# Expert token gather and result scatter split into 32-row pieces, with empty pieces skipped by per-tile row counts

A Trainium2 kernel in raw Bass, reviewed for correctness before it was run.

## The reference

~~~python
import math
import jax, jax.numpy as jnp
from jax import lax
import numpy as np
D_MODEL = 1024
BATCH = 1
SEQ = 512
DEPTH = 1
ATTN_HEADS = 8
ATTN_HEAD_DIM = D_MODEL // 16
ATTN_WIDTH = ATTN_HEADS * ATTN_HEAD_DIM
RET_HEADS = 4
RET_HEAD_DIM = D_MODEL // 8
RET_WIDTH = RET_HEADS * RET_HEAD_DIM
MIX_WIDTH = ATTN_WIDTH + RET_WIDTH
N_IN_SLICES = 7
MOBA_BLOCK = 256
MOBA_TOPK = 3
Q_BLOCK = 128
RET_CHUNK = 256
REL_BUCKETS = 32
REL_MAX_DIST = 128
ROPE_BASE = 10000.0
N_GROUPS = 4
EXPERTS_PER_GROUP = 8
N_EXPERTS = N_GROUPS * EXPERTS_PER_GROUP
D_EXPERT = D_MODEL // 2
TOP_K_INNER = 2
ALPHA = (2.0 * DEPTH) ** 0.25
BETA = (8.0 * DEPTH) ** -0.25
LN_EPS = 1e-5
kernel_name = "hymba_moba_retnet_hmoe_deepnorm"
def layer_norm(x, g, b):
    xf = x.astype(jnp.float32)
    mu = jnp.mean(xf, -1, keepdims=True)
    var = jnp.mean(jnp.square(xf - mu), -1, keepdims=True)
    return ((xf - mu) * lax.rsqrt(var + LN_EPS) * g + b).astype(x.dtype)
def rms_norm(x, g):
    xf = x.astype(jnp.float32)
    return (xf * lax.rsqrt(jnp.mean(jnp.square(xf), -1, keepdims=True) + LN_EPS) * g).astype(x.dtype)
def t5_bucket(dist):
    n = jnp.maximum(dist, 0)
    max_exact = REL_BUCKETS // 2
    nf = jnp.maximum(n, 1).astype(jnp.float32)
    large = max_exact + (jnp.log(nf / max_exact) / math.log(REL_MAX_DIST / max_exact)
                         * (REL_BUCKETS - max_exact)).astype(jnp.int32)
    large = jnp.minimum(large, REL_BUCKETS - 1)
    return jnp.where(n < max_exact, n, large)
def rope(t, pos):
    half = t.shape[-1] // 2
    inv = ROPE_BASE ** (-jnp.arange(half, dtype=jnp.float32) / half)
    ang = pos[:, None].astype(jnp.float32) * inv[None, :]
    cos, sin = jnp.cos(ang), jnp.sin(ang)
    tf = t.astype(jnp.float32)
    t1, t2 = tf[..., :half], tf[..., half:]
    return jnp.concatenate([t1 * cos - t2 * sin, t1 * sin + t2 * cos], -1).astype(t.dtype)
def moba_attention(q, k, v, rel_table):
    B, H, S, Dh = q.shape
    L = MOBA_BLOCK
    nb = S // L
    topk = min(MOBA_TOPK, nb)
    scale = Dh ** -0.5
    k_blk = k.reshape(B, H, nb, L, Dh)
    v_blk = v.reshape(B, H, nb, L, Dh)
    k_mean = jnp.mean(k_blk.astype(jnp.float32), axis=3)
    n_chunks = S // Q_BLOCK
    q_chunks = q.reshape(B, H, n_chunks, Q_BLOCK, Dh).transpose(2, 0, 1, 3, 4)
    table_t = rel_table.astype(jnp.float32).T
    head_idx = jnp.arange(H)[None, :, None, None, None]
    gather = jax.vmap(jax.vmap(lambda kb, idx: kb[idx]))
    def one_chunk(args):
        qc, c = args
        q_pos = c * Q_BLOCK + jnp.arange(Q_BLOCK)
        own = (c * Q_BLOCK) // L
        gate = jnp.einsum('bhqd,bhnd->bhqn', qc.astype(jnp.float32), k_mean)
        gate = jnp.where(jnp.arange(nb) < own, gate, -jnp.inf)
        _, sel = lax.top_k(gate, topk)
        sel_valid = sel < own
        k_sel = gather(k_blk, sel)
        v_sel = gather(v_blk, sel)
        s_sel = jnp.einsum('bhqd,bhqtld->bhqtl', qc, k_sel).astype(jnp.float32) * scale
        k_pos_sel = sel[..., None] * L + jnp.arange(L)
        bucket_sel = t5_bucket(q_pos[None, None, :, None, None] - k_pos_sel)
        s_sel = s_sel + table_t[head_idx, bucket_sel]
        s_sel = jnp.where(sel_valid[..., None], s_sel, -jnp.inf)
        start = own * L
        k_own = lax.dynamic_slice_in_dim(k, start, L, axis=2)
        v_own = lax.dynamic_slice_in_dim(v, start, L, axis=2)
        s_own = jnp.einsum('bhqd,bhld->bhql', qc, k_own).astype(jnp.float32) * scale
        dist_own = q_pos[:, None] - (start + jnp.arange(L))[None, :]
        s_own = s_own + table_t[:, t5_bucket(dist_own)][None]
        s_own = jnp.where(dist_own[None, None] >= 0, s_own, -jnp.inf)
        logits = jnp.concatenate([s_sel.reshape(B, H, Q_BLOCK, topk * L), s_own], -1)
        p = jax.nn.softmax(logits, axis=-1)
        p_sel = p[..., :topk * L].reshape(B, H, Q_BLOCK, topk, L).astype(v.dtype)
        p_own = p[..., topk * L:].astype(v.dtype)
        return (jnp.einsum('bhqtl,bhqtld->bhqd', p_sel, v_sel)
                + jnp.einsum('bhql,bhld->bhqd', p_own, v_own))
    out = lax.map(one_chunk, (q_chunks, jnp.arange(n_chunks)))
    return out.transpose(1, 2, 0, 3, 4).reshape(B, H, S, Dh)
def retention_chunkwise(q, k, v):
    B, H, S, Dk = q.shape
    Dv = v.shape[-1]
    C = RET_CHUNK
    n = S // C
    gammas = 1.0 - jnp.exp(jnp.linspace(math.log(1.0 / 32), math.log(1.0 / 512), H, dtype=jnp.float32))
    log_g = jnp.log(gammas)
    idx = jnp.arange(C, dtype=jnp.float32)
    diff = idx[:, None] - idx[None, :]
    decay_inner = jnp.where(diff[None] >= 0, jnp.exp(jnp.maximum(diff, 0.0)[None] * log_g[:, None, None]), 0.0)
    q_decay = jnp.exp((idx[None, :] + 1.0) * log_g[:, None])[None, :, :, None]
    k_decay = jnp.exp((C - 1.0 - idx[None, :]) * log_g[:, None])[None, :, :, None]
    chunk_decay = jnp.exp(C * log_g)[None, :, None, None]
    def to_chunks(t):
        return t.astype(jnp.float32).reshape(B, H, n, C, t.shape[-1]).transpose(2, 0, 1, 3, 4)
    def step(R, xs):
        qi, ki, vi = xs
        s = jnp.einsum('bhqd,bhkd->bhqk', qi, ki) * decay_inner
        inner = jnp.einsum('bhqk,bhkv->bhqv', s, vi)
        cross = jnp.einsum('bhqd,bhdv->bhqv', qi * q_decay, R)
        R = R * chunk_decay + jnp.einsum('bhkd,bhkv->bhdv', ki * k_decay, vi)
        return R, inner + cross
    R0 = jnp.zeros((B, H, Dk, Dv), jnp.float32)
    _, out = lax.scan(step, R0, (to_chunks(q), to_chunks(k), to_chunks(v)))
    return out.transpose(1, 2, 0, 3, 4).reshape(B, H, S, Dv)
def hybrid_mixer(h, w_in, attn_out_gain, rel_table, w_out):
    B, S, _ = h.shape
    proj = jnp.einsum('bsd,de->bse', h, w_in)
    pad = (-S) % MOBA_BLOCK
    proj = jnp.pad(proj, ((0, 0), (0, pad), (0, 0)))
    Sp = S + pad
    aq, ak, av, rq, rk, rv, rg = jnp.split(proj, N_IN_SLICES, axis=-1)
    def heads(t, nh):
        return t.reshape(B, Sp, nh, -1).transpose(0, 2, 1, 3)
    attn = moba_attention(heads(aq, ATTN_HEADS), heads(ak, ATTN_HEADS), heads(av, ATTN_HEADS), rel_table)
    attn = rms_norm(attn.transpose(0, 2, 1, 3).reshape(B, Sp, ATTN_WIDTH), attn_out_gain)
    pos = jnp.arange(Sp)
    rqh = rope(heads(rq, RET_HEADS), pos)
    rkh = rope(heads(rk, RET_HEADS), pos) * (RET_HEAD_DIM ** -0.5)
    ret = retention_chunkwise(rqh, rkh, heads(rv, RET_HEADS))
    mu = jnp.mean(ret, -1, keepdims=True)
    var = jnp.mean(jnp.square(ret - mu), -1, keepdims=True)
    ret = (ret - mu) * lax.rsqrt(var + LN_EPS)
    ret = ret.transpose(0, 2, 1, 3).reshape(B, Sp, RET_WIDTH)
    ret = (jax.nn.silu(rg.astype(jnp.float32)) * ret).astype(h.dtype)
    cat = jnp.concatenate([attn, ret], -1)[:, :S]
    return jnp.einsum('bse,ed->bsd', cat, w_out)
def hierarchical_moe(x2d, w_rg, b_rg, w_re, b_re, w_gu, w_dn):
    T, D = x2d.shape
    g_prob = jax.nn.softmax((x2d @ w_rg).astype(jnp.float32) + b_rg.astype(jnp.float32), axis=-1)
    g_p, g_idx = lax.top_k(g_prob, 1)
    e_logits = ((x2d @ w_re).astype(jnp.float32) + b_re.astype(jnp.float32)).reshape(T, N_GROUPS, EXPERTS_PER_GROUP)
    e_logits = jnp.take_along_axis(e_logits, jnp.broadcast_to(g_idx[:, :, None], (T, 1, EXPERTS_PER_GROUP)), axis=1)[:, 0]
    e_prob = jax.nn.softmax(e_logits, axis=-1)
    e_p, e_idx = lax.top_k(e_prob, TOP_K_INNER)
    e_p = e_p / jnp.sum(e_p, -1, keepdims=True)
    weights = g_p * e_p
    flat_e = (g_idx * EXPERTS_PER_GROUP + e_idx).reshape(-1)
    order = jnp.argsort(flat_e)
    xs = x2d[order // TOP_K_INNER]
    sizes = jnp.bincount(flat_e, length=N_EXPERTS).astype(jnp.int32)
    gu = lax.ragged_dot(xs, w_gu, sizes)
    hid = jax.nn.silu(gu[:, :D_EXPERT]) * gu[:, D_EXPERT:]
    y = lax.ragged_dot(hid, w_dn, sizes)
    y = jnp.zeros_like(y).at[order].set(y).reshape(T, TOP_K_INNER, D)
    return jnp.sum(y * weights[..., None].astype(y.dtype), axis=1)
def setup_inputs(seed: int = 0) -> dict:
    key = jax.random.key(seed)
    ks = jax.random.split(key, 16)
    f32 = jnp.float32
    x = jax.random.normal(ks[0], (BATCH, SEQ, D_MODEL), f32)
    w_in = jax.random.normal(ks[1], (DEPTH, D_MODEL, N_IN_SLICES * ATTN_WIDTH), f32) * D_MODEL ** -0.5
    col = jnp.arange(N_IN_SLICES * ATTN_WIDTH) // ATTN_WIDTH
    v_cols = (col == 2) | (col == 5)
    w_in = w_in * jnp.where(v_cols, BETA, 1.0).astype(f32)
    attn_out_gain = 1.0 + 0.02 * jax.random.normal(ks[2], (DEPTH, ATTN_WIDTH), f32)
    rel_bias_table = 0.5 * jax.random.normal(ks[3], (REL_BUCKETS, ATTN_HEADS), f32)
    w_out = jax.random.normal(ks[4], (DEPTH, MIX_WIDTH, D_MODEL), f32) * MIX_WIDTH ** -0.5 * BETA
    ln1_g = 1.0 + 0.02 * jax.random.normal(ks[5], (DEPTH, D_MODEL), f32)
    ln1_b = 0.02 * jax.random.normal(ks[6], (DEPTH, D_MODEL), f32)
    w_router_group = jax.random.normal(ks[7], (DEPTH, D_MODEL, N_GROUPS), f32) * D_MODEL ** -0.5
    b_router_group = 0.01 * jax.random.normal(ks[8], (DEPTH, N_GROUPS), f32)
    w_router_expert = jax.random.normal(ks[9], (DEPTH, D_MODEL, N_EXPERTS), f32) * D_MODEL ** -0.5
    b_router_expert = 0.01 * jax.random.normal(ks[10], (DEPTH, N_EXPERTS), f32)
    w_gate_up = jax.random.normal(ks[11], (DEPTH, N_EXPERTS, D_MODEL, 2 * D_EXPERT), f32) * D_MODEL ** -0.5 * BETA
    w_down = jax.random.normal(ks[12], (DEPTH, N_EXPERTS, D_EXPERT, D_MODEL), f32) * D_EXPERT ** -0.5 * BETA
    ln2_g = 1.0 + 0.02 * jax.random.normal(ks[13], (DEPTH, D_MODEL), f32)
    ln2_b = 0.02 * jax.random.normal(ks[14], (DEPTH, D_MODEL), f32)
    return {"x": x, "w_in": w_in, "attn_out_gain": attn_out_gain, "rel_bias_table": rel_bias_table,
            "w_out": w_out, "ln1_g": ln1_g, "ln1_b": ln1_b, "w_router_group": w_router_group,
            "b_router_group": b_router_group, "w_router_expert": w_router_expert,
            "b_router_expert": b_router_expert, "w_gate_up": w_gate_up, "w_down": w_down,
            "ln2_g": ln2_g, "ln2_b": ln2_b}
def reference(x, w_in, attn_out_gain, rel_bias_table, w_out, ln1_g, ln1_b, w_router_group,
              b_router_group, w_router_expert, b_router_expert, w_gate_up, w_down, ln2_g, ln2_b):
    B, S, D = x.shape
    h = x
    for l in range(DEPTH):
        mix = hybrid_mixer(h, w_in[l], attn_out_gain[l], rel_bias_table, w_out[l])
        h = layer_norm(ALPHA * h + mix, ln1_g[l], ln1_b[l])
        ffn = hierarchical_moe(h.reshape(B * S, D), w_router_group[l], b_router_group[l],
                               w_router_expert[l], b_router_expert[l], w_gate_up[l], w_down[l]).reshape(B, S, D)
        h = layer_norm(ALPHA * h + ffn, ln2_g[l], ln2_b[l])
    return h
_drawn_inputs = setup_inputs
def setup_inputs(seed=0):
    import zlib
    import numpy as np
    out = dict(_drawn_inputs(seed))
    spreads = {}
    factors = {'attn_out_gain': 23.628,
     'ln1_b': 2.678,
     'b_router_group': 63.271,
     'b_router_expert': 56.269,
     'ln2_g': 7.446,
     'ln2_b': 7.87}
    for name, (base, spread) in spreads.items():
        noise = np.random.default_rng([zlib.crc32(name.encode()), seed]).standard_normal(out[name].shape)
        drawn = base * np.exp(spread * noise) if base else spread * noise
        out[name] = __import__('jax').numpy.asarray(drawn.astype(out[name].dtype))
    for name, factor in factors.items():
        out[name] = (out[name] * factor).astype(out[name].dtype)
    return out
~~~

## The kernel before

This version passed the check below.

Parts that the change does not touch are left out, as marked.

~~~python
import math
from contextlib import ExitStack
import numpy as np
import concourse.bass as bass
from concourse import mybir
F32 = mybir.dt.float32
F32R = mybir.dt.float32r
U32 = mybir.dt.uint32
I32 = mybir.dt.int32
ALU = mybir.AluOpType
ACT = mybir.ActivationFunctionType
AX = mybir.AxisListType.X
P = 128
SEQ, D = 512, 1024
NT = SEQ // P
KC = D // P
HALF = 512
SLICES = 7
HA, DA = 8, 64
HR, DR = 4, 128
BUCKETS, MAX_DIST = 32, 128
NG, EPG = 4, 8
NE = NG * EPG
DE = 512
ALPHA = 2.0 ** 0.25
EPS = 1e-5
NEG = -1e30
IN_UNITS = SLICES * KC // 2
OUT_UNITS = KC
FRONT = IN_UNITS + OUT_UNITS
TU = KC + DE // P
RAW = TU
RAW_FRONT = 6
SPLIT = 4
MAXT = 40
SKIP = 1 << 20
RQ, RK, RV, RG, AQ, AK, AV = 3, 4, 5, 6, 0, 1, 2
ORDER = [RQ, RK, RV, RG, AQ, AK, AV]
LINE = 3 * P
def shape_constants():
    f = np.float32
    half = DR // 2
    inv = f(10000.0) ** (-np.arange(half, dtype=f) / f(half))
    ang = np.arange(SEQ, dtype=f)[:, None] * inv[None, :]
    rope = np.stack([np.cos(ang), np.sin(ang)], 1).astype(f)
    gam = f(1) - np.exp(np.linspace(math.log(1 / 32), math.log(1 / 512), HR).astype(f))
    log_g = np.log(gam).astype(f)
    dist = (np.arange(SEQ)[None, :] - np.arange(P)[:, None])[:, None, :]
    decay = np.where(dist >= 0, np.exp(np.maximum(dist, 0).astype(f) * log_g[None, :, None]), 0)
    decay = (decay * DR ** -0.5).astype(f)
    n = 2 * P - 1 - np.arange(LINE)
    nf = np.maximum(n, 1).astype(f)
    ex = BUCKETS // 2
    large = ex + (np.log(nf / f(ex)) / f(math.log(MAX_DIST / ex)) * f(BUCKETS - ex)).astype(np.int32)
    bucket = np.where(n < ex, np.maximum(n, 0), np.minimum(large, BUCKETS - 1))
    pick = np.zeros((BUCKETS + 1, LINE + P), f)
    pick[bucket, np.arange(LINE)] = 1
    pick[:BUCKETS, :LINE][:, n < 0] = 0
    pick[BUCKETS, :LINE][n < 0] = NEG
    pick[BUCKETS - 1, LINE:] = 1
    r = np.arange(P)
    mats = np.zeros((P, 4 * P + 2 * NE + MAXT + NT), f)
    mats[:, 0:P] = np.eye(P)
    mats[:, P:2 * P] = r[:, None] < r[None, :]
    mats[:, 2 * P:3 * P] = 1
    e = np.arange(NE)
    mats[:NE, 3 * P:3 * P + NE] = e[:, None] < e[None, :]
    mats[:NE, 3 * P + NE:3 * P + 2 * NE] = e[:, None] <= e[None, :]
    mats[:, 3 * P + 2 * NE:-NT - P] = np.arange(MAXT)[None, :]
    mats[:, -NT - P:-NT] = np.eye(P)[::-1]
    mats[:, -NT:] = r[:, None] + P * np.arange(NT)[None, :]
    return {"c_rope": rope, "c_decay": decay, "c_pick": pick, "c_mats": mats}
def layer_kernel(nc, x, w_in, gain, rel, w_out, ln1_g, ln1_b, w_rg, b_rg, w_re, b_re, w_gu, w_dn,
# ... lines 74 to 80 left out
    line_d = nc.dram_tensor("bias_line", (HA, LINE), F32).ap()
    h_d = nc.dram_tensor("h_rows", (SEQ, D), F32).ap()
    list_d = nc.dram_tensor("tile_list", (P * MAXT, 4), U32).ap()
    y_d = nc.dram_tensor("y_rows", (2 * SEQ, D), F32).ap()
    with ExitStack() as ctx:
        def sb(name, shape, dt=F32):
            return ctx.enter_context(nc.sbuf_tensor(name, shape, dt))
        def sem(name):
            return ctx.enter_context(nc.semaphore(name))
        bank = [ctx.enter_context(nc.psum_tensor(f"bank{i}", [P, HALF], F32)) for i in range(8)]
        h_sb = sb("h_sb", [P, NT, D])
        raw = sb("raw", [P, RAW, D])
        w_hi = sb("w_hi", [P, SPLIT, D], F32R)
        w_lo = sb("w_lo", [P, SPLIT, D], F32R)
        act_hi = sb("act_hi", [P, KC, SEQ], F32R)
        act_lo = sb("act_lo", [P, KC, SEQ], F32R)
        mats = sb("mats", [P, 4 * P + 2 * NE + MAXT + NT])
        ident, before, ones = mats[:, 0:P], mats[:, P:2 * P], mats[:, 2 * P:3 * P]
        e_before = mats[0:NE, 3 * P:3 * P + NE]
        e_upto = mats[0:NE, 3 * P + NE:3 * P + 2 * NE]
        iota = mats[:, 3 * P + 2 * NE:3 * P + 2 * NE + MAXT]
        flip = mats[:, 3 * P + 2 * NE + MAXT:3 * P + 2 * NE + MAXT + P]
        token = mats[:, 3 * P + 2 * NE + MAXT + P:]
        qT = sb("qT", [P, 2, HA // 2, SEQ])
        v_sb = sb("v_sb", [P, NT, HALF])
        rT = sb("rT", [P, 2, HR, SEQ])
        rv_sb = sb("rv_sb", [P, NT, HALF])
        cat = sb("cat", [P, NT, D])
        work = sb("work", [P, 4, HALF])
        gain_b = sb("gain_b", [P, HALF])
        small = sb("small", [P, 128])
        rope = raw[:, 11, 0:NT * DR].rearrange("p (i a n) -> p i a n", i=NT, a=2)
        bias_t = raw[:, 6:8, :].rearrange("p a (b n) -> p (a b) n", n=2 * P)
        decay_t = raw[:, 8:10, :].rearrange("p a (b n) -> p (a b) n", n=SEQ)
        pick = raw[0:BUCKETS + 1, 10, 0:LINE + P]
        tab = raw[0:BUCKETS + 1, 10, 512:512 + HA]
        line_s = raw[0:HA, 11, 512:512 + LINE]
        turned_t = raw[:, 10:12, :].rearrange("p a (b n) -> p (a b) n", n=2 * P)
        far = small[:, 0:HA]
        hT = qT[:, :, :, :].rearrange("p a b n -> p (a b) n")
        ln1 = rT[:, 1, :, :].rearrange("p (a b) n -> p a (b n)", a=2)
        ln2 = rT[:, 0, :, :].rearrange("p (a b) n -> p a (b n)", a=2)
        xg = v_sb[:, 0:2, :].rearrange("p a n -> p (a n)")
        y_sb = v_sb[:, 2:4, :].rearrange("p a n -> p (a n)")
        hid = rv_sb[:, 0, :]
        sig = rv_sb[:, 1, :]
        xgT_hi, xgT_lo = act_hi[:, 0:2, :], act_lo[:, 0:2, :]
        hidT_hi, hidT_lo = act_hi[:, 2, :], act_lo[:, 2, :]
        NL = NG + NE
        wr = rv_sb[:, 2, 0:KC * NL].rearrange("p (c n) -> p c n", c=KC)
        br = rv_sb[:, 3, 0:NL]
        room = cat[:, :, :].rearrange("p i n -> p (i n)")
        def by_expert(k):
            return room[:, k * NT * NE:(k + 1) * NT * NE].rearrange("p (i e) -> p i e", i=NT)
        logit = room[:, 0:NT * NL].rearrange("p (i e) -> p i e", i=NT)
        g_prob, g_mask, member, n_tl = by_expert(2), by_expert(3), by_expert(4), by_expert(5)
        ends = room[0:NE, 6 * NT * NE:6 * NT * NE + MAXT]
        e_log, e_prob, pick1, pick2 = by_expert(7), by_expert(8), by_expert(9), by_expert(10)
        rank, tmp_a, tmp_b = by_expert(11), by_expert(12), by_expert(13)
        col = room[:, 14 * NT * NE:15 * NT * NE].rearrange("p (k i) -> p k i", i=NT)
        top = room[:, 15 * NT * NE:15 * NT * NE + 2 * NT * 8].rearrange("p (k i e) -> p k i e", k=2, i=NT)
        topi = room[:, 16 * NT * NE:16 * NT * NE + 2 * NT * 8].bitcast(U32).rearrange(
            "p (k i e) -> p k i e", k=2, i=NT)
        entry = room[:, 17 * NT * NE:17 * NT * NE + 8 * NT].bitcast(U32).rearrange(
            "p (i j w) -> p i j w", i=NT, j=2)
        entry_w = room[:, 17 * NT * NE:17 * NT * NE + 8 * NT].rearrange("p (i j w) -> p i j w", i=NT, j=2)
        place = room[:, 18 * NT * NE:18 * NT * NE + 2 * NT].bitcast(U32).rearrange("p (j i) -> p j i", j=2)
        tiles = room[:, 19 * NT * NE:19 * NT * NE + 4 * MAXT].bitcast(U32).rearrange("p (t w) -> p t w", w=4)
        stats = sb("stats", [P, NT, 2, 6])
        mv = sb("mv", [P, NT, 2])
        tlist = sb("tlist", [1, MAXT + 2], I32)
        g_idx = sb("g_idx", [P, 1], U32)
        s_ent = sb("s_ent", [P, 4], U32)
        x_in, mats_in, pick_in, rope_in, decay_in, bias_in, gain_in, router_in, ln1_in, ln2_in = [
            sem(n) for n in ("x_in", "mats_in", "pick_in", "rope_in", "decay_in", "bias_in",
                             "gain_in", "router_in", "ln1_in", "ln2_in")]
        raw_in = [sem(f"raw_in{i}") for i in range(RAW)]
        hi_done, lo_done, split_used = sem("hi_done"), sem("lo_done"), sem("split_used")
        xT_ps, act_hi_ok, act_lo_ok = sem("xT_ps"), sem("act_hi_ok"), sem("act_lo_ok")
        proj_done, proj_out = sem("proj_done"), sem("proj_out")
        roped, rope_ps, rT_ok = sem("roped"), sem("rope_ps"), sem("rT_ok")
        line_ps, line_ok, line_out, far_ok = sem("line_ps"), sem("line_ok"), sem("line_out"), sem("far_ok")
        rs_ps, rs_ok, ro_ps, ro_ok, r_sqrt = (sem(n) for n in ("rs_ps", "rs_ok", "ro_ps", "ro_ok", "r_sqrt"))
        r_var = sem("r_var")
        sc_ps, max_ok, exp_ok, pT_ps, pT_ok, o_ps, o_ok = (
            sem(n) for n in ("sc_ps", "max_ok", "exp_ok", "pT_ps", "pT_ok", "o_ps", "o_ok"))
        rms_var, rms_sqrt, cat_ok, catT_ps = (sem(n) for n in ("rms_var", "rms_sqrt", "cat_ok", "catT_ps"))
        mix_ps, ln_var, ln_sqrt, h_ok, h_out, hT_ps, hT_ok = (
            sem(n) for n in ("mix_ps", "ln_var", "ln_sqrt", "h_ok", "h_out", "hT_ps", "hT_ok"))
        rl_ps, rl_ok, r_exp, m_ok, rank_ps, nt_ok, tb_ps, le_ok, ent_ok, fill_ok, fill_out, ents_out = (
            sem(n) for n in ("rl_ps", "rl_ok", "r_exp", "m_ok", "rank_ps", "nt_ok", "tb_ps", "le_ok",
                             "ent_ok", "fill_ok", "fill_out", "ents_out"))
        el_ps, tlist_ok, tiles_in, pool_id = sem("el_ps"), sem("tlist_ok"), sem("tiles_in"), sem("pool_id")
        g_idx_ok, xg_in, xg_ps, xg_hi, xg_ok = (sem(n) for n in ("g_idx_ok", "xg_in", "xg_ps", "xg_hi", "xg_ok"))
        gu_ps, sig_ok, hid_ok, hidT_ps, hidT_hi_ok, hidT_ok = (
            sem(n) for n in ("gu_ps", "sig_ok", "hid_ok", "hidT_ps", "hidT_hi_ok", "hidT_ok"))
        y_ps, y_ok, ent_cur, y_out = sem("y_ps"), sem("y_ok"), sem("ent_cur"), sem("y_out")
        xg_zero, g_idx_first = sem("xg_zero"), sem("g_idx_first")
        y_in = [sem(f"y_in{i}") for i in range(2)]
        f_sum, f_var, f_sqrt, f_norm, f_gain, f_ok, out_sem = (
            sem(n) for n in ("f_sum", "f_var", "f_sqrt", "f_norm", "f_gain", "f_ok", "out_sem"))
        dve_seq = sem("dve_seq")
        bias_ps, bias_ok = sem("bias_ps"), sem("bias_ok")
        block = ctx.enter_context(nc.Block())
        def raw_slot(u):
            return u % RAW_FRONT
        def unit_view(ring, slot, u):
            v = ring[:, slot, :]
            return v.rearrange("p (c n) -> p c n", c=2) if u < IN_UNITS else v
        @block.sync
        def _(sp):
            for i in range(NT):
                sp.dma_start(h_sb[:, i, :], x_d[i]).then_inc(x_in, 16)
            for u in range(FRONT):
                if u >= RAW_FRONT:
                    sp.wait_ge(lo_done, u - RAW_FRONT + 1)
                s = raw_slot(u)
                src = win_d[ORDER[u // 4], u % 4] if u < IN_UNITS else wout_d[u - IN_UNITS]
                sp.dma_start(unit_view(raw, s, u), src).then_inc(raw_in[s], 16)
            for c in range(TU):
                if c < RAW_FRONT:
                    sp.wait_ge(lo_done, FRONT - RAW_FRONT + c + 1)
                elif c == RAW_FRONT:
                    sp.wait_ge(max_ok, NT * HA)
                src = gu_d[0, c] if c < KC else dn_d[0, c - KC]
                sp.dma_start(raw[:, c, :], src).then_inc(raw_in[c], 16)
            sp.wait_ge(tlist_ok, 1)
            n_tiles = sp.value_load(tlist[0:1, MAXT:MAXT + 1], min_val=2, max_val=MAXT - 1)
            with sp.Fori(1, n_tiles) as t:
                e = sp.value_load(tlist[0:1, bass.ds(t, 1)], min_val=0, max_val=NE - 1)
                for c in range(TU):
                    sp.wait_ge(lo_done, t * TU + FRONT - TU + c + 1)
                    src = gu_d[bass.ds(e, 1), c] if c < KC else dn_d[bass.ds(e, 1), c - KC]
                    sp.dma_start(raw[:, c, :], src.rearrange("e p n -> (e p) n")).then_inc(raw_in[c], 16)
            sp.wait_ge(y_out, n_tiles * 16)
            y_rows = y_d.rearrange("(i p j) n -> i p (j n)", p=P, j=2)
            for i in range(NT):
                if i >= 2:
                    sp.wait_ge(f_sum, i - 1)
                sp.dma_start(raw[:, 2 * (i % 2):2 * (i % 2) + 2, :].rearrange("p a n -> p (a n)"),
                             y_rows[i]).then_inc(y_in[i % 2], 16)
            for i in range(NT):
                sp.wait_ge(f_ok, i + 1)
                sp.dma_start(out_d[i], h_sb[:, i, :]).then_inc(out_sem, 16)
            sp.wait_ge(out_sem, NT * 16)
        @block.tensor
        def _(pe):
            def passes(o, l_hi, l_lo, r_hi, r_lo, start, stop):
                pe.matmul(o, l_hi, r_hi, start=start, stop=False)
                pe.matmul(o, l_lo, r_hi, start=False, stop=False)
                return pe.matmul(o, l_hi, r_lo, start=False, stop=stop)
            pe.wait_ge(mats_in, 16)
            pe.wait_ge(x_in, NT * 16)
            for c in range(KC):
                if c >= 4:
                    pe.wait_ge(act_lo_ok, c - 3)
                for i in range(NT):
                    mm = pe.transpose(bank[4 + c % 4][:, i * P:(i + 1) * P],
                                      h_sb[:, i, c * P:(c + 1) * P], ident)
                mm.then_inc(xT_ps, 1)
            pe.wait_ge(act_lo_ok, KC)
            pe.wait_ge(pick_in, 32)
            pe.wait_ge(line_ok, 1)
            pe.matmul(bank[4][0:HA, 0:LINE], tab, pick[:, 0:LINE], start=True, stop=True)
            pe.matmul(bank[5][:, 0:HA], pick[:, LINE:LINE + P], tab, start=True, stop=True).then_inc(line_ps, 1)
            def rope_transposes(q, i):
                n = NT * q + i
                pe.wait_ge(roped, n + 1)
# ... lines 249 to 283 left out
            for k in range(4):
                pe.matmul(bank[4 + k][:, :], flip, turned_t[:, 2 * k:2 * k + 2, :], start=True,
                          stop=True).then_inc(bias_ps, 1)
            pe.wait_ge(bias_ok, 4)
            pe.wait_ge(proj_out, 4 * SLICES)
            for h in range(HR):
                for j in range(NT):
                    n = NT * h + j
                    if n >= 2:
                        pe.wait_ge(rs_ok, n - 1)
                    pe.matmul(bank[4 + n % 2][:, 0:SEQ - j * P], rT[:, 1, h, j * P:(j + 1) * P],
                              rT[:, 0, h, j * P:SEQ], start=True, stop=True).then_inc(rs_ps, 1)
                if h >= 2:
                    pe.wait_ge(ro_ok, h - 1)
# ... lines 298 to 306 left out
            def scores(n):
# ... lines 308 to 311 left out
                pe.matmul(bank[4 + n % 2][:, 0:(i + 1) * P], qT[a:a + DA, 0, h // 2, i * P:(i + 1) * P],
                          qT[a:a + DA, 1, h // 2, 0:(i + 1) * P], start=True, stop=True).then_inc(sc_ps, 1)
            def turn(n):
                i = n // HA
# ... lines 316 to 360 left out
                pe.wait_ge(h_ok, i + 1)
                for a in range(2):
                    n = 2 * i + a
                    if n >= 2:
                        pe.wait_ge(hT_ok, n - 1)
                    for c in range(4):
                        mm = pe.transpose(bank[n % 2][:, c * P:(c + 1) * P],
                                          h_sb[:, i, (4 * a + c) * P:(4 * a + c + 1) * P], ident)
                    mm.then_inc(hT_ps, 1)
            pe.wait_ge(router_in, 64)
            for i in range(NT):
                pe.wait_ge(hT_ok, 2 * i + 2)
                for c in range(KC):
                    mm = pe.matmul(bank[2][:, i * NL:(i + 1) * NL], hT[:, c, i * P:(i + 1) * P],
                                   wr[:, c, :], start=(c == 0), stop=(c == KC - 1))
            mm.then_inc(rl_ps, 1)
            pe.wait_ge(m_ok, 1)
            M = member
            for i in range(NT):
                for k in range(i + 1):
                    pe.matmul(bank[3][:, i * NE:(i + 1) * NE], before if k == i else ones, M[:, k, :],
                              start=(k == 0), stop=(k == i))
            for k in range(NT):
                mm = pe.matmul(bank[4][0:NE, 0:P], M[:, k, :], ones, start=(k == 0), stop=(k == NT - 1))
            mm.then_inc(rank_ps, 1)
            pe.wait_ge(nt_ok, 1)
            ntl = n_tl[0:NE].rearrange("p i e -> p (i e)")
            pe.matmul(bank[5][:, 0:NE], ntl, e_before, start=True, stop=True)
            pe.matmul(bank[6][0:NE, 0:P], e_upto, ntl, start=True, stop=True)
            pe.matmul(bank[7][0:1, MAXT:MAXT + 1], ones[0:NE, 0:1], ntl[:, 0:1], start=True,
                      stop=True).then_inc(tb_ps, 1)
            pe.wait_ge(le_ok, 1)
            pe.matmul(bank[7][0:1, 0:MAXT], ones[0:NE, 0:1], ends, start=True, stop=True).then_inc(el_ps, 1)
            def gathered(t):
                pe.wait_ge(xg_in, t * 16 + 16)
                for c in range(KC):
                    mm = pe.transpose(bank[4 + c // 4][:, (c % 4) * P:(c % 4 + 1) * P],
                                      xg[:, c * P:(c + 1) * P], ident)
                mm.then_inc(xg_ps, 1)
            pe.wait_ge(tlist_ok, 1)
            n_tiles = pe.value_load(tlist[0:1, MAXT:MAXT + 1], min_val=2, max_val=MAXT - 1)
            gathered(0)
            with pe.Fori(0, n_tiles) as t:
                pe.wait_ge(xg_ok, t * 2 + 2)
                pe.wait_ge(hid_ok, t * 2)
                for c in range(KC):
                    pe.wait_ge(lo_done, t * TU + FRONT + c + 1)
                    slot = (FRONT + c) % SPLIT
                    cut = slice((c % 4) * P, (c % 4 + 1) * P)
                    for a in range(2):
                        cols = [w[:, slot, :].rearrange("p (g n) -> p g n", g=2)[:, :, a * 256:(a + 1) * 256]
                                for w in (w_hi, w_lo)]
                        o = bank[a][:, :].rearrange("p (g n) -> p g n", g=2)
                        mm = passes(o, xgT_hi[:, c // 4, cut], xgT_lo[:, c // 4, cut],
                                    cols[0], cols[1], c == 0, c == KC - 1)
                        if a == 0 and c == KC - 1:
                            mm.then_inc(gu_ps, 1)
                    mm.then_inc(split_used, 1)
                gathered(t + 1)
                def turn_hidden(a):
                    pe.wait_ge(hid_ok, t * 2 + a + 1)
                    for k in range(2):
                        mm = pe.transpose(bank[6 + a][:, k * P:(k + 1) * P],
                                          hid[:, (2 * a + k) * P:(2 * a + k + 1) * P], ident)
                    mm.then_inc(hidT_ps, 1)
                turn_hidden(0)
                pe.wait_ge(y_ok, t)
                for k in range(4):
# ... lines 429 to 441 left out
        def _(dve):
# ... lines 443 to 495 left out
            for h in range(HR):
                for j in range(NT):
                    n = NT * h + j
                    dve.wait_ge(rs_ps, n + 1)
                    if j == 0 and h:
                        dve.wait_ge(ro_ps, h)
                    dve.tensor_tensor(work[:, j, 0:SEQ - j * P], bank[4 + n % 2][:, 0:SEQ - j * P],
                                      decay_t[:, h, 0:SEQ - j * P], ALU.mult).then_inc(rs_ok, 1)
                dve.wait_ge(ro_ps, h + 1)
                o = bank[6 + h % 2][:, :].rearrange("p (i n) -> p i n", i=NT)
# ... lines 506 to 511 left out
                if h:
                    dve.wait_ge(r_sqrt, h)
                dve.tensor_scalar(small[:, 16:20], mv[:, :, 1], EPS, None, ALU.add).then_inc(r_var, 1)
                dve.wait_ge(r_sqrt, h + 1)
                step(dve.reciprocal(rcol, small[:, 20:24]))
# ... lines 517 to 526 left out
            for n in range(NT * HA + 1):
                if n < NT * HA:
# ... lines 529 to 541 left out
                    dve.tensor_scalar(small[:, 44 + n % 2:45 + n % 2], small[:, 40 + n % 2:41 + n % 2], -1.0,
                                      None, ALU.mult).then_inc(max_ok, 1)
                if n >= HA and n % HA == 0:
                    i = n // HA - 1
# ... lines 546 to 567 left out
            for u in range(IN_UNITS + 4, FRONT):
                split_lo(u)
            def norm_sums(i, done):
                for a in range(2):
                    ins = dve.bn_stats(stats[:, i, a, :], h_sb[:, i, a * HALF:(a + 1) * HALF])
                step(ins)
                step(dve.bn_aggr(mv[:, i, :], stats[:, i, :, :]))
                dve.tensor_scalar(small[:, 100 + i:101 + i], mv[:, i, 1:2], EPS, None, ALU.add).then_inc(done, 1)
            def normed(i, g_b, root, done, n):
                dve.wait_ge(root, i + 1)
                step(dve.reciprocal(small[:, 108 + i:109 + i], small[:, 104 + i:105 + i]))
                step(dve.tensor_scalar(h_sb[:, i, :], h_sb[:, i, :], mv[:, i, 0:1], small[:, 108 + i:109 + i],
                                       ALU.subtract, ALU.mult))
                step(dve.tensor_tensor(h_sb[:, i, :], h_sb[:, i, :], g_b[:, 0, :], ALU.mult))
                dve.tensor_tensor(h_sb[:, i, :], h_sb[:, i, :], g_b[:, 1, :], ALU.add).then_inc(done, 1)
            for i in range(NT):
                if i < NT - 1:
# ... lines 585 to 631 left out
            step(dve.reciprocal(col[:, 7, :], col[:, 6, :]))
            dve.tensor_scalar(tmp_b, g_mask, -1.0, None, ALU.add)
            step(dve.tensor_tensor(e_prob, e_prob, over(col[:, 7, :], NE), ALU.mult))
            step(dve.tensor_tensor(e_prob, e_prob, tmp_b, ALU.add))
# ... lines 636 to 655 left out
            for j in range(2):
                dve.tensor_tensor(entry_w[:, :, j, 2], col[:, 12 + j, :], col[:, 3, :], ALU.mult)
                dve.tensor_copy(entry[:, :, j, 0], token)
                ins = dve.tensor_scalar(entry[:, :, j, 1], token, 2.0, float(j), ALU.mult, ALU.add)
            step(ins)
            dve.wait_ge(rank_ps, 1)
            counts = bank[4][0:NE, 0:P]
            ntl = n_tl[0:NE].rearrange("p i e -> p (i e)")
            step(dve.tensor_scalar(ntl, counts, 0.0, None, ALU.is_gt))
            for k in range(1, NT):
                step(dve.scalar_tensor_tensor(out=ntl, in0=counts, scalar=float(k * P), in1=ntl,
                                              op0=ALU.is_gt, op1=ALU.add))
            dve.tensor_scalar(ntl[0:1, :], ntl[0:1, :], 1.0, None, ALU.max).then_inc(nt_ok, 1)
            step(dve.tensor_copy(rank, bank[3][:, 0:NT * NE].rearrange("p (i e) -> p i e", i=NT)))
            dve.wait_ge(tb_ps, 1)
            step(dve.tensor_copy(small[0:NE, 120:121], bank[6][0:NE, 0:1]))
            dve.tensor_scalar(ends, iota[0:NE, 0:MAXT], small[0:NE, 120:121], None, ALU.is_ge).then_inc(le_ok, 1)
            tb = bank[5][:, 0:NE].unsqueeze(1).to_broadcast([P, NT, NE])
            for j, pk in enumerate((pick1, pick2)):
                dve.tensor_tensor(tmp_a, pk, rank, ALU.mult)
                step(dve.tensor_tensor(tmp_b, pk, tb, ALU.mult))
                dve.tensor_reduce(col[:, 14, :], tmp_a, AX, ALU.add)
                step(dve.tensor_reduce(col[:, 15, :], tmp_b, AX, ALU.add))
                step(dve.tensor_scalar(col[:, 16, :], col[:, 14, :], float(P), None, ALU.is_ge))
                for k in range(2, NT):
                    step(dve.scalar_tensor_tensor(out=col[:, 16, :], in0=col[:, 14, :], scalar=float(k * P),
                                                  in1=col[:, 16, :], op0=ALU.is_ge, op1=ALU.add))
                step(dve.tensor_tensor(col[:, 15, :], col[:, 15, :], col[:, 16, :], ALU.add))
                step(dve.scalar_tensor_tensor(out=col[:, 14, :], in0=col[:, 16, :], scalar=-float(P),
                                              in1=col[:, 14, :], op0=ALU.mult, op1=ALU.add))
                step(dve.scalar_tensor_tensor(out=col[:, 17 + j, :], in0=col[:, 14, :], scalar=float(MAXT),
                                              in1=col[:, 15, :], op0=ALU.mult, op1=ALU.add))
                dve.tensor_copy(place[:, j, :], col[:, 17 + j, :]).then_inc(ent_ok, 1)
            dve.wait_ge(el_ps, 1)
            step(dve.tensor_scalar(tlist[0:1, 0:MAXT], bank[7][0:1, 0:MAXT], float(NE - 1), None, ALU.min))
            dve.tensor_copy(tlist[0:1, MAXT:MAXT + 1], bank[7][0:1, MAXT:MAXT + 1]).then_inc(tlist_ok, 1)
            dve.wait_ge(tlist_ok, 1)
            n_tiles = dve.value_load(tlist[0:1, MAXT:MAXT + 1], min_val=2, max_val=MAXT - 1)
            def tokens_lo(n):
                for a in range(2):
                    dve.wait_ge(xg_hi, n + a + 1)
                    dve.tensor_tensor(xgT_lo[:, a, :], bank[4 + a][:, :], xgT_hi[:, a, :].bitcast(F32),
                                      ALU.subtract).then_inc(xg_ok, 1)
            tokens_lo(0)
            with dve.Fori(0, n_tiles) as t:
                def weights_lo(c):
                    s = (FRONT + c) % SPLIT
                    dve.wait_ge(hi_done, t * TU + FRONT + c + 1)
                    dve.tensor_tensor(w_lo[:, s, :], raw[:, c, :], w_hi[:, s, :].bitcast(F32),
                                      ALU.subtract).then_inc(lo_done, 1)
                def hidden_lo(a):
                    dve.wait_ge(hidT_hi_ok, t * 2 + a + 1)
                    cut = slice(a * 256, (a + 1) * 256)
                    dve.tensor_tensor(hidT_lo[:, cut], bank[6 + a][:, 0:256], hidT_hi[:, cut].bitcast(F32),
                                      ALU.subtract).then_inc(hidT_ok, 1)
                for c in range(TU - 1):
                    weights_lo(c)
                for a in range(2):
                    dve.wait_ge(sig_ok, t * 2 + a + 1)
                    cut = slice(a * 256, (a + 1) * 256)
                    dve.tensor_tensor(hid[:, cut], sig[:, cut], bank[a][:, 256:512],
                                      ALU.mult).then_inc(hid_ok, 1)
                hidden_lo(0)
                weights_lo(TU - 1)
                hidden_lo(1)
                tokens_lo(t * 2 + 2)
            for i in range(NT):
                dve.wait_ge(y_in[i % 2], 16 * (i // 2 + 1))
                yr = raw[:, 2 * (i % 2):2 * (i % 2) + 2, :]
                step(dve.scalar_tensor_tensor(out=h_sb[:, i, :], in0=h_sb[:, i, :], scalar=ALPHA,
                                              in1=yr[:, 0, :], op0=ALU.mult, op1=ALU.add))
                dve.tensor_tensor(h_sb[:, i, :], h_sb[:, i, :], yr[:, 1, :], ALU.add).then_inc(f_sum, 1)
# ... lines 728 to 735 left out
        def _(act):
# ... lines 737 to 783 left out
            act.wait_ge(roped, 2 * NT)
            act.dma_start(turned_t, bass.AP(tensor=line_d.tensor, offset=line_d.offset,
                                            ap=[[1, P], [LINE, HA], [1, 2 * P]])).then_inc(bias_in, 16)
            for k in range(4):
                act.wait_ge(bias_ps, k + 1)
# ... lines 789 to 797 left out
            act.dma_start(br[:, NG:NL], b_re[0].partition_broadcast(P)).then_inc(router_in, 16)
            for to, g, b, done in ((ln1, ln1_g, ln1_b, ln1_in), (ln2, ln2_g, ln2_b, ln2_in)):
                act.dma_start(to[:, 0, :], g[0].partition_broadcast(P)).then_inc(done, 16)
                act.dma_start(to[:, 1, :], b[0].partition_broadcast(P)).then_inc(done, 16)
            def turned_probs(n):
                i = n // HA
# ... lines 804 to 847 left out
            def expert(t):
# ... lines 849 to 868 left out
                hidden_hi(1)
                tokens_hi(None, t + 1)
            def rows_out(n):
                act.wait_ge(split_used, n * TU + FRONT)
                act.wait_ge(ent_cur, n)
                for a in range(2):
                    ins = act.activation(y_sb[:, a * HALF:(a + 1) * HALF], bank[2 + a][:, :], ACT.Copy,
                                         scale=s_ent[:, 2:3].bitcast(F32))
                ins.then_inc(y_ok, 1)
            act.wait_ge(tlist_ok, 1)
            n_tiles = act.value_load(tlist[0:1, MAXT:MAXT + 1], min_val=2, max_val=MAXT - 1)
            tokens_hi(None, 0)
            expert(0)
            with act.Fori(1, n_tiles) as t:
                expert(t)
            rows_out(n_tiles)
            for i in range(NT):
                act.wait_ge(f_var, i + 1)
                act.activation(small[:, 104 + i:105 + i], small[:, 100 + i:101 + i], ACT.Sqrt).then_inc(f_sqrt, 1)
        @block.gpsimd
        def _(pool):
            pool.wait_ge(xT_ps, 2 * KC)
            pool.memset(tiles, SKIP).then_inc(fill_ok, 1)
            pool.memset(xg, 0.0).then_inc(xg_zero, 1)
            pool.wait_ge(fill_ok, 1)
            rows = list_d.rearrange("(p t) w -> p t w", p=P)
            pool.dma_start(rows, tiles).then_inc(fill_out, 16)
            for i in range(NT):
                pool.wait_ge(h_ok, i + 1)
                pool.dma_start(h_d.rearrange("(i p) n -> i p n", p=P)[i], h_sb[:, i, :]).then_inc(h_out, 16)
            pool.wait_ge(fill_out, 16)
            for j in range(2):
                pool.wait_ge(ent_ok, j + 1)
                for i in range(NT):
                    pool.indirect_dma_start(
                        out=list_d, out_offset=bass.IndirectOffsetOnAxis(ap=place[:, j, i:i + 1], axis=0),
                        in_=entry[:, i, j, :], in_offset=None, bounds_check=P * MAXT - 1,
                        oob_is_err=False).then_inc(ents_out, 16)
            pool.wait_ge(ents_out, 2 * NT * 16)
            pool.dma_start(tiles, rows).then_inc(tiles_in, 16)
            pool.wait_ge(tiles_in, 16)
            pool.wait_ge(tlist_ok, 1)
            n_tiles = pool.value_load(tlist[0:1, MAXT:MAXT + 1], min_val=2, max_val=MAXT - 1)
            pool.wait_ge(h_out, NT * 16)
            pool.wait_ge(xg_zero, 1)
            def gather(t, index_ok, count):
                pool.tensor_copy(g_idx[:, :], tiles[:, bass.ds(t, 1), 0]).then_inc(index_ok, 1)
                pool.wait_ge(h_out, NT * 16)
                pool.wait_ge(index_ok, count)
                pool.indirect_dma_start(
                    out=xg, out_offset=None, in_=h_d,
                    in_offset=bass.IndirectOffsetOnAxis(ap=g_idx[:, 0:1], axis=0),
                    bounds_check=SEQ - 1, oob_is_err=False).then_inc(xg_in, 16)
            gather(0, g_idx_first, 1)
            with pool.Fori(0, n_tiles) as t:
                pool.wait_ge(xg_ps, t + 1)
                gather(t + 1, g_idx_ok, t + 1)
                pool.wait_ge(y_out, t * 16)
                pool.tensor_copy(s_ent[:, :], tiles[:, bass.ds(t, 1), :].rearrange("p a w -> p (a w)")
                                 ).then_inc(ent_cur, 1)
                pool.wait_ge(tiles_in, 16)
                pool.wait_ge(ent_cur, t + 1)
                pool.wait_ge(y_ok, t + 1)
                pool.indirect_dma_start(
                    out=y_d, out_offset=bass.IndirectOffsetOnAxis(ap=s_ent[:, 1:2], axis=0),
                    in_=y_sb, in_offset=None, bounds_check=2 * SEQ - 1, oob_is_err=False).then_inc(y_out, 16)
_INS = ["x", "w_in", "attn_out_gain", "rel_bias_table", "w_out", "ln1_g", "ln1_b", "w_router_group",
        "b_router_group", "w_router_expert", "b_router_expert", "w_gate_up", "w_down", "ln2_g", "ln2_b"]
_CONSTS = ["c_rope", "c_decay", "c_pick", "c_mats"]
def kernel(**inputs):
    import numpy as _np
    import concourse.bacc as _bacc
    from concourse import mybir as _mybir
    from concourse.bass_utils import run_bass_kernel_spmd as _run
    nc = _bacc.Bacc("TRN2", target_bir_lowering=False, num_devices=1)
    arrays, args = {}, []
    consts = shape_constants()
    for name in _INS + _CONSTS:
        a = _np.ascontiguousarray(inputs[name] if name in _INS else consts[name])
        arrays[f"in_{name}_dram"] = a
        args.append(nc.dram_tensor(f"in_{name}_dram", a.shape, _mybir.dt.from_np(a.dtype), kind="ExternalInput").ap())
    out = nc.dram_tensor("out_0_dram", (1, SEQ, D), _mybir.dt.float32, kind="ExternalOutput").ap()
    layer_kernel(nc, *args, out)
    r = _run(nc, [arrays], core_ids=[0])
    return r.results[0]["out_0_dram"]
~~~

## The change

Each 128-row expert tile is mostly padding, so the row gather from `h_d` and the scatter into `y_d` are cut into four indirect DMAs of 32 rows, and a piece after the first is issued only if the tile has rows in it. The row count per tile comes from comparing the tile list with `SEQ`, summing over partitions with a ones matmul in bank 7 and storing the result in `rows_of`. A second copy of the list, `pieces`, puts every piece's indices on partitions 0 to 31. A skipped piece is meant to add its 16 to the DMA semaphore through `sem_inc`, so that every tile still adds exactly 64.

~~~diff
--- before.py
+++ after.py
@@ -32,8 +32,10 @@
 RAW = TU
 RAW_FRONT = 6
 SPLIT = 4
 MAXT = 40
+PIECE = 32
+PIECES = P // PIECE
 SKIP = 1 << 20
 RQ, RK, RV, RG, AQ, AK, AV = 3, 4, 5, 6, 0, 1, 2
 ORDER = [RQ, RK, RV, RG, AQ, AK, AV]
 LINE = 3 * P
@@ -147,10 +149,15 @@
         place = room[:, 18 * NT * NE:18 * NT * NE + 2 * NT].bitcast(U32).rearrange("p (j i) -> p j i", j=2)
         tiles = room[:, 19 * NT * NE:19 * NT * NE + 4 * MAXT].bitcast(U32).rearrange("p (t w) -> p t w", w=4)
         stats = sb("stats", [P, NT, 2, 6])
         mv = sb("mv", [P, NT, 2])
+        valid = room[:, 21 * NT * NE:21 * NT * NE + MAXT]
+        pieces = room[0:PIECE, 22 * NT * NE:22 * NT * NE + PIECES * MAXT * 4].bitcast(U32).rearrange(
+            "p (q t w) -> p q t w", q=PIECES, w=4)
         tlist = sb("tlist", [1, MAXT + 2], I32)
-        g_idx = sb("g_idx", [P, 1], U32)
+        rows_of = sb("rows_of", [1, MAXT], I32)
+        g_idx = sb("g_idx", [PIECE, PIECES], U32)
+        s_idx = sb("s_idx", [PIECE, PIECES], U32)
         s_ent = sb("s_ent", [P, 4], U32)
         x_in, mats_in, pick_in, rope_in, decay_in, bias_in, gain_in, router_in, ln1_in, ln2_in = [
             sem(n) for n in ("x_in", "mats_in", "pick_in", "rope_in", "decay_in", "bias_in",
                              "gain_in", "router_in", "ln1_in", "ln2_in")]
@@ -175,12 +182,14 @@
         gu_ps, sig_ok, hid_ok, hidT_ps, hidT_hi_ok, hidT_ok = (
             sem(n) for n in ("gu_ps", "sig_ok", "hid_ok", "hidT_ps", "hidT_hi_ok", "hidT_ok"))
         y_ps, y_ok, ent_cur, y_out = sem("y_ps"), sem("y_ok"), sem("ent_cur"), sem("y_out")
         xg_zero, g_idx_first = sem("xg_zero"), sem("g_idx_first")
+        s_idx_ok = sem("s_idx_ok")
         y_in = [sem(f"y_in{i}") for i in range(2)]
         f_sum, f_var, f_sqrt, f_norm, f_gain, f_ok, out_sem = (
             sem(n) for n in ("f_sum", "f_var", "f_sqrt", "f_norm", "f_gain", "f_ok", "out_sem"))
         dve_seq = sem("dve_seq")
+        valid_ok, valid_ps, rows_ok = sem("valid_ok"), sem("valid_ps"), sem("rows_ok")
         bias_ps, bias_ok = sem("bias_ps"), sem("bias_ok")
         block = ctx.enter_context(nc.Block())
         def raw_slot(u):
             return u % RAW_FRONT
@@ -211,9 +220,9 @@
                 for c in range(TU):
                     sp.wait_ge(lo_done, t * TU + FRONT - TU + c + 1)
                     src = gu_d[bass.ds(e, 1), c] if c < KC else dn_d[bass.ds(e, 1), c - KC]
                     sp.dma_start(raw[:, c, :], src.rearrange("e p n -> (e p) n")).then_inc(raw_in[c], 16)
-            sp.wait_ge(y_out, n_tiles * 16)
+            sp.wait_ge(y_out, n_tiles * (16 * PIECES))
             y_rows = y_d.rearrange("(i p j) n -> i p (j n)", p=P, j=2)
             for i in range(NT):
                 if i >= 2:
                     sp.wait_ge(f_sum, i - 1)
@@ -390,10 +399,12 @@
             pe.matmul(bank[7][0:1, MAXT:MAXT + 1], ones[0:NE, 0:1], ntl[:, 0:1], start=True,
                       stop=True).then_inc(tb_ps, 1)
             pe.wait_ge(le_ok, 1)
             pe.matmul(bank[7][0:1, 0:MAXT], ones[0:NE, 0:1], ends, start=True, stop=True).then_inc(el_ps, 1)
+            pe.wait_ge(valid_ok, 1)
+            pe.matmul(bank[7][0:1, 0:MAXT], ones[:, 0:1], valid, start=True, stop=True).then_inc(valid_ps, 1)
             def gathered(t):
-                pe.wait_ge(xg_in, t * 16 + 16)
+                pe.wait_ge(xg_in, t * 16 * PIECES + 16 * PIECES)
                 for c in range(KC):
                     mm = pe.transpose(bank[4 + c // 4][:, (c % 4) * P:(c % 4 + 1) * P],
                                       xg[:, c * P:(c + 1) * P], ident)
                 mm.then_inc(xg_ps, 1)
@@ -690,8 +701,12 @@
             step(dve.tensor_scalar(tlist[0:1, 0:MAXT], bank[7][0:1, 0:MAXT], float(NE - 1), None, ALU.min))
             dve.tensor_copy(tlist[0:1, MAXT:MAXT + 1], bank[7][0:1, MAXT:MAXT + 1]).then_inc(tlist_ok, 1)
             dve.wait_ge(tlist_ok, 1)
             n_tiles = dve.value_load(tlist[0:1, MAXT:MAXT + 1], min_val=2, max_val=MAXT - 1)
+            dve.wait_ge(tiles_in, 16 * (1 + PIECES))
+            dve.tensor_scalar(valid, tiles[:, :, 0], float(SEQ), None, ALU.is_lt).then_inc(valid_ok, 1)
+            dve.wait_ge(valid_ps, 1)
+            dve.tensor_copy(rows_of[0:1, :], bank[7][0:1, 0:MAXT]).then_inc(rows_ok, 1)
             def tokens_lo(n):
                 for a in range(2):
                     dve.wait_ge(xg_hi, n + a + 1)
                     dve.tensor_tensor(xgT_lo[:, a, :], bank[4 + a][:, :], xgT_hi[:, a, :].bitcast(F32),
@@ -905,34 +920,54 @@
                         in_=entry[:, i, j, :], in_offset=None, bounds_check=P * MAXT - 1,
                         oob_is_err=False).then_inc(ents_out, 16)
             pool.wait_ge(ents_out, 2 * NT * 16)
             pool.dma_start(tiles, rows).then_inc(tiles_in, 16)
-            pool.wait_ge(tiles_in, 16)
-            pool.wait_ge(tlist_ok, 1)
+            for q in range(PIECES):
+                pool.dma_start(pieces[:, q, :, :], list_d.rearrange("(q p t) w -> q p t w", q=PIECES, p=PIECE)[q]
+                               ).then_inc(tiles_in, 16)
+            pool.wait_ge(tiles_in, 16 * (1 + PIECES))
             n_tiles = pool.value_load(tlist[0:1, MAXT:MAXT + 1], min_val=2, max_val=MAXT - 1)
             pool.wait_ge(h_out, NT * 16)
+            pool.wait_ge(rows_ok, 1)
             pool.wait_ge(xg_zero, 1)
+            def for_pieces(n_rows, copy, done):
+                copy(0)
+                for q in range(1, PIECES):
+                    with pool.If(n_rows > q * PIECE):
+                        copy(q)
+                    with pool.Else():
+                        pool.sem_inc(done, 16)
             def gather(t, index_ok, count):
-                pool.tensor_copy(g_idx[:, :], tiles[:, bass.ds(t, 1), 0]).then_inc(index_ok, 1)
+                n_rows = pool.value_load(rows_of[0:1, bass.ds(t, 1)], min_val=0, max_val=P)
+                pool.tensor_copy(g_idx[:, :], pieces[:, :, bass.ds(t, 1), 0].rearrange("p q t -> p (q t)")
+                                 ).then_inc(index_ok, 1)
                 pool.wait_ge(h_out, NT * 16)
                 pool.wait_ge(index_ok, count)
-                pool.indirect_dma_start(
-                    out=xg, out_offset=None, in_=h_d,
-                    in_offset=bass.IndirectOffsetOnAxis(ap=g_idx[:, 0:1], axis=0),
-                    bounds_check=SEQ - 1, oob_is_err=False).then_inc(xg_in, 16)
+                def copy(q):
+                    pool.indirect_dma_start(
+                        out=xg[q * PIECE:(q + 1) * PIECE, :], out_offset=None, in_=h_d,
+                        in_offset=bass.IndirectOffsetOnAxis(ap=g_idx[:, q:q + 1], axis=0),
+                        bounds_check=SEQ - 1, oob_is_err=False).then_inc(xg_in, 16)
+                for_pieces(n_rows, copy, xg_in)
             gather(0, g_idx_first, 1)
             with pool.Fori(0, n_tiles) as t:
                 pool.wait_ge(xg_ps, t + 1)
                 gather(t + 1, g_idx_ok, t + 1)
-                pool.wait_ge(y_out, t * 16)
+                n_rows = pool.value_load(rows_of[0:1, bass.ds(t, 1)], min_val=0, max_val=P)
+                pool.tensor_copy(s_idx[:, :], pieces[:, :, bass.ds(t, 1), 1].rearrange("p q t -> p (q t)")
+                                 ).then_inc(s_idx_ok, 1)
                 pool.tensor_copy(s_ent[:, :], tiles[:, bass.ds(t, 1), :].rearrange("p a w -> p (a w)")
                                  ).then_inc(ent_cur, 1)
-                pool.wait_ge(tiles_in, 16)
-                pool.wait_ge(ent_cur, t + 1)
+                pool.wait_ge(tiles_in, 16 * (1 + PIECES))
+                pool.wait_ge(s_idx_ok, t + 1)
                 pool.wait_ge(y_ok, t + 1)
-                pool.indirect_dma_start(
-                    out=y_d, out_offset=bass.IndirectOffsetOnAxis(ap=s_ent[:, 1:2], axis=0),
-                    in_=y_sb, in_offset=None, bounds_check=2 * SEQ - 1, oob_is_err=False).then_inc(y_out, 16)
+                def copy(q):
+                    pool.indirect_dma_start(
+                        out=y_d, out_offset=bass.IndirectOffsetOnAxis(ap=s_idx[:, q:q + 1], axis=0),
+                        in_=y_sb[q * PIECE:(q + 1) * PIECE, :], in_offset=None, bounds_check=2 * SEQ - 1,
+                        oob_is_err=False).then_inc(y_out, 16)
+                for_pieces(n_rows, copy, y_out)
+                pool.wait_ge(y_out, t * (16 * PIECES) + 16 * PIECES)
 _INS = ["x", "w_in", "attn_out_gain", "rel_bias_table", "w_out", "ln1_g", "ln1_b", "w_router_group",
         "b_router_group", "w_router_expert", "b_router_expert", "w_gate_up", "w_down", "ln2_g", "ln2_b"]
 _CONSTS = ["c_rope", "c_decay", "c_pick", "c_mats"]
 def kernel(**inputs):
~~~

## The check

The check is the build for the chip, then a run in the instruction-level simulator with its race detector on. The run must end, and the outputs must be finite and agree with the reference within bounds. The ways it can end:

A. it passes
B. a data race: two accesses to the same memory (SBUF, PSUM or DRAM) that nothing orders, a PSUM bank conflict among them
C. a semaphore race: a wait that different increments can meet, or an increment or clear that is not ordered with a wait and can change what the wait sees
D. deadlock or hang: instructions wait on each other for ever, whether the build finds the cycle, the simulator stops, or the run times out
E. NaN or inf turns up in an output or on the way
F. wrong values: finite, but they differ from the reference by more than the check allows
G. a read of memory that was never written or still holds another tile's data, or an access out of bounds
H. the build refuses the kernel: no space, an operand or instruction that the hardware rules do not allow, or a check of the builder such as low-precision accumulation
I. the chip stops the program with an error

## The review, before the run

**`tlist` on the Pool engine (least trusted).** DVE writes `tlist[0:1, MAXT:MAXT + 1]` in the `tensor_copy` that ends in `.then_inc(tlist_ok, 1)`. SP, PE, ACT and DVE all still wait on `tlist_ok` before their `value_load`.

The change removes Pool's `pool.wait_ge(tlist_ok, 1)`. Before its `n_tiles = pool.value_load(tlist[0:1, MAXT:MAXT + 1], ...)`, Pool now has only `pool.wait_ge(tiles_in, 16 * (1 + PIECES))`.

- `tiles_in` comes from Pool's own five DMAs, which follow `ents_out` at 128, which follows `ent_ok` at 2.
- On DVE the second `ent_ok` comes before `dve.wait_ge(el_ps, 1)` and both `tlist` writes. So `ent_ok` does not cover those writes.
- `pool.wait_ge(rows_ok, 1)` would cover them, since DVE signals it later than `tlist_ok`, but it stands after the load.
- `h_out`, `fill_out` and `xT_ps` are all earlier events.

No chain orders the write before the read. In time, DVE needs two tiny instructions, while Pool goes through two rounds of DMA completion at about 2 µs each by the Trainium skill's "DMA: Bandwidth & Descriptors". The value read is therefore probably right. A detector that follows ordering rather than luck still reports the pair.

**Start-up cycle.** DVE waits for `tiles_in` at 80, Pool needs only `ent_ok`, PE needs `valid_ok`, DVE needs `valid_ps`, and Pool then needs `rows_ok`. There is no loop.

**Bank 7.** The count matmul overwrites columns 0 to 39. DVE has waited on `tlist_ok`, and its first read went through `step`, so both reads precede `valid_ok`. `turn_hidden(1)` reuses the bank only after `hid_ok`, which DVE signals after the `rows_of` copy. Safe.

**`xg_in`.** Each tile adds 4 × 16, by DMA or `sem_inc`, as the code is written. PE waits for `t * 64 + 64`, the full sum. The next gather follows `xg_ps`, so `xg` and `g_idx` are not reused in flight.

**`y_out`.** As the code is written, each trip adds 64, and Pool waits for `64t + 64` at the end of the trip. SP waits for `n_tiles * 64`. `s_idx` is therefore free before it is rewritten. `ent_cur` at `t + 1` still implies all older scatters are done, so ACT's write of `y_sb` is ordered. `s_ent` is rewritten only after `y_ok` for the previous tile.

**`tiles_in`.** Five DMAs share it, but every reader waits for the total, 80.

**Layout.** `valid` takes columns 2688 to 2727 of `room`, and `pieces` takes 2816 to 3455 of 4096. `tiles` ends at 2592, so nothing overlaps. `(q p t)` with q = 4, p = 32 and t = 40 covers 5120 rows and matches `slot * MAXT + tile`.

**Counts.** Slots within a tile fill from 0, so valid rows are a prefix and `n_rows > q * PIECE` is the right test. Expert 0's forced tile may have 0 rows; piece 0 still runs and its SKIP indices are out of bounds and dropped. The look-ahead tile index is at most 39, inside `rows_of`.

**Stale rows.** Skipped pieces leave older finite tokens or the initial zeros in `xg`, and their results are never scattered. No NaN arises.

**Numerics and dtypes.** U32 tokens and 1 << 20 convert exactly to fp32, and counts up to 128 convert exactly to I32.

**Space.** Tensors total about 210.4 KB per partition against about 212,800 bytes usable. The additions are under 200 bytes.

**Builder.** The rearrange `p q t -> p (q t)` merges an inner dimension of size 1 whose stride does not chain (160 against 4). The existing `(e p)` merge already relies on size-1 dimensions being ignored. `If`, `Else` and `sem_inc` on Pool are new here and carry a small risk.

Chances: A 8%, B 82%, C 2%, D 2%, E 0.5%, F 1%, G 2%, H 2%, I 0.5%.

Forecast: B

## The result

The version failed with a data race.

~~~text
RaceCondition: Single-core race (core 0)
READ(tlist) without proper synchronization with prior op WRITE(tlist) which is DVE instruction #438, but this READ is only synchronized with DVE instructions through #436.
Prior Instruction I-2835 : DVE TensorCopy wait:S[dve_seq]>=167 out=[dt.int32@tlist_set+40:[[42, 1], [1, 1]]] in=[dt.float32@bank7_set+40:[[512, 1], [1, 1]]]  update:S[tlist_ok]++1
Current Instruction I-3657 :  PL TensorLoad wait:S[tiles_in]>=80 out=[R[Pool_tmp_load_tlist_3656]] in=[dt.int32@tlist_set+40:[[42, 1], [1, 1]]] 
~~~

## The repair

A later version passed the same check. Against the failing version:

~~~diff
--- before.py
+++ after.py
@@ -919,29 +919,30 @@
                         out=list_d, out_offset=bass.IndirectOffsetOnAxis(ap=place[:, j, i:i + 1], axis=0),
                         in_=entry[:, i, j, :], in_offset=None, bounds_check=P * MAXT - 1,
                         oob_is_err=False).then_inc(ents_out, 16)
             pool.wait_ge(ents_out, 2 * NT * 16)
             pool.dma_start(tiles, rows).then_inc(tiles_in, 16)
             for q in range(PIECES):
                 pool.dma_start(pieces[:, q, :, :], list_d.rearrange("(q p t) w -> q p t w", q=PIECES, p=PIECE)[q]
                                ).then_inc(tiles_in, 16)
             pool.wait_ge(tiles_in, 16 * (1 + PIECES))
+            pool.wait_ge(tlist_ok, 1)
             n_tiles = pool.value_load(tlist[0:1, MAXT:MAXT + 1], min_val=2, max_val=MAXT - 1)
             pool.wait_ge(h_out, NT * 16)
             pool.wait_ge(rows_ok, 1)
             pool.wait_ge(xg_zero, 1)
             def for_pieces(n_rows, copy, done):
                 copy(0)
                 for q in range(1, PIECES):
                     with pool.If(n_rows > q * PIECE):
                         copy(q)
                     with pool.Else():
-                        pool.sem_inc(done, 16)
+                        pool.inc_swdge_sem([done], [16])
             def gather(t, index_ok, count):
                 n_rows = pool.value_load(rows_of[0:1, bass.ds(t, 1)], min_val=0, max_val=P)
                 pool.tensor_copy(g_idx[:, :], pieces[:, :, bass.ds(t, 1), 0].rearrange("p q t -> p (q t)")
                                  ).then_inc(index_ok, 1)
                 pool.wait_ge(h_out, NT * 16)
                 pool.wait_ge(index_ok, count)
                 def copy(q):
                     pool.indirect_dma_start(
                         out=xg[q * PIECE:(q + 1) * PIECE, :], out_offset=None, in_=h_d,
~~~

## Which parts matter

Each of these was run through the same check:

- only the part of the repair at lines 938 to 938 (from `pool.sem_inc(done, 16)`) of the failing version: failed with a data race, as before

## Why

**The fault.** Pool reads the tile count from `tlist` without being ordered after DVE's write of it. The version before had `pool.wait_ge(tlist_ok, 1)` just before `n_tiles = pool.value_load(tlist[0:1, MAXT:MAXT + 1], ...)`. The change removed that line while replacing the single `tiles_in` wait with `pool.wait_ge(tiles_in, 16 * (1 + PIECES))`, which is 16 × 5 = 80.

**The write.** On DVE the order is:

1. the last `dve.tensor_copy(place[:, j, :], ...)`, which raises `ent_ok` to 2;
2. `dve.wait_ge(el_ps, 1)`, then the `tensor_scalar` into `tlist[0:1, 0:MAXT]`;
3. the `tensor_copy` into `tlist[0:1, MAXT:MAXT + 1]`, which raises `tlist_ok`.

The tool's prior instruction I-2835 is the third step. It writes `tlist_set+40`, and `MAXT` is 40.

**The read.** The tool's current instruction I-3657 is a Pool `TensorLoad` of the same `tlist_set+40` with `wait:S[tiles_in]>=80`. Going backwards, `tiles_in` comes from Pool's own five DMAs. Those follow `pool.wait_ge(ents_out, 2 * NT * 16)`, which counts eight indirect DMAs, the last four issued after `ent_ok` reached 2. The newest DVE event behind the read is therefore the second `place` copy.

The message says the read is synchronised with DVE only through #436, while the write is #438. That gap of two fits the two `tlist` writes after the `place` copy, though the numbering of #436 itself is not printed.

**What did not help.** `pool.wait_ge(rows_ok, 1)` would have covered the write, because DVE raises `rows_ok` later. It stands two lines after the load. DVE's own wait on `tiles_in` orders Pool before DVE, which is the wrong direction.

**The repair.** It puts `pool.wait_ge(tlist_ok, 1)` back ahead of the `value_load`. `tlist_ok` is raised by the writing instruction itself, so the read now follows the write. This is a cure, since it adds the missing order.

The other edit replaces `pool.sem_inc(done, 16)` with `pool.inc_swdge_sem([done], [16])`. Run alone, that edit still failed with a data race, as before. It changes how skipped pieces add their 16, in code that Pool reaches only after the reported read, so it has nothing to do with this race.

**Not settled.** The wait on its own was not run. The `sem_inc` edit may therefore be needed for a later failure that the race hid, or it may be unnecessary. Moving the load below `pool.wait_ge(rows_ok, 1)` would also give the order from the code as read; not run.

## On a chip

By the code, nothing on a chip forces DVE's write before Pool's read, and a stale count would give Pool a different trip count from the other engines, which could hang the kernel or lose rows. In practice the read is probably late enough: Pool sits through two dependent rounds of DMA, while DVE needs a small matmul and two short instructions, and the Trainium skill's page "DMA: Bandwidth & Descriptors" puts the fixed cost of a DMA near 2 µs. No chip run is shown.

## The review in hindsight

The review was right. The deciding step was to trace what Pool's remaining wait implies: "`tiles_in` comes from Pool's own five DMAs, which follow `ents_out` at 128, which follows `ent_ok` at 2." It then placed the second `ent_ok` ahead of both `tlist` writes on DVE. It also saw that `rows_ok` covers the write but stands after the load. The tool names the same pair and the same wait at 80.

One point was treated lightly. The review counted `sem_inc` as an ordinary part of the 4 × 16 total on `xg_in` and `y_out`, and called it only a small risk for the builder. The repair replaced that call, and no run shown says whether the original would have passed once the race was gone. That item was less closed than the "Each tile adds 4 × 16, by DMA or `sem_inc`" line suggests.

## What to carry to other kernels

When a change rewrites a group of waits, take each removed wait and name each access it protected; for a read, follow the remaining waits back to the last event they prove on the writing engine. If that event comes before the write in the writer's order, the read is unordered, even when a long DMA chain makes it late in time. A wait that would prove enough does no good below the read. `value_load` of a loop bound is a memory read like any other, and each engine that loads it needs its own order after the write.
